# A change to a kernel

A Trainium2 kernel in Tile for eight cores. Each change is traced through the code before it is run; then its result is given, and at the end why.

## The inputs

From the reference program:

~~~python
D_MODEL = 1024
BATCH = 1
SEQ = 1024
DEPTH = 1
GRID_W = 64
CTX_LEN = 256
S5_WIDTH = D_MODEL // 2
S5_GROUP = 16
S5_GROUPS = S5_WIDTH // S5_GROUP
S5_STATE = 64
CONV_WIDTH = D_MODEL - S5_WIDTH
CONV_K = 31
MIX_WIDTH = S5_WIDTH + CONV_WIDTH
IN_COLS = S5_WIDTH + 2 * CONV_WIDTH
D_FF = 4 * D_MODEL
EPS_RMS = 1e-6
EPS_LN = 1e-5
DT_MIN = 1e-3
DT_MAX = 1e-1
kernel_name = "hybrid_s5_conformer_prefix_dit_block"
_drawn_inputs = setup_float32
def setup_float32(seed: int = 0) -> dict:
    key = jax.random.key(0)
    ks = jax.random.split(key, 26)
    f32 = jnp.float32
    G, P, H = S5_GROUPS, S5_STATE, S5_GROUP
    def nrm(k, shape, scale):
        return jax.random.normal(k, shape, f32) * scale
    return {
        'x': nrm(ks[0], (BATCH, SEQ, D_MODEL), 1.0),
        'c': nrm(ks[1], (BATCH, D_MODEL), 1.0),
        'ctx': nrm(ks[2], (BATCH, CTX_LEN, D_MODEL), 1.0),
        'c_ctx': nrm(ks[3], (D_MODEL,), 1.0),
        'ada_w': nrm(ks[4], (DEPTH, D_MODEL, 6 * D_MODEL), 0.5 * D_MODEL ** -0.5),
        'ada_b': nrm(ks[5], (DEPTH, 6 * D_MODEL), 0.01),
        'norm1_g': 1.0 + nrm(ks[6], (DEPTH, D_MODEL), 0.02),
        'w_in': nrm(ks[7], (DEPTH, D_MODEL, IN_COLS), D_MODEL ** -0.5),
        's5_lam_re': -0.5 + nrm(ks[8], (DEPTH, 2, G, P), 0.01),
        's5_lam_im': jnp.pi * jnp.arange(P, dtype=f32) + nrm(ks[9], (DEPTH, 2, G, P), 0.01),
        's5_log_dt': jax.random.uniform(ks[10], (DEPTH, 2, G), f32, math.log(DT_MIN), math.log(DT_MAX)),
        's5_b_re': nrm(ks[11], (DEPTH, 2, G, P, H), (2 * H) ** -0.5),
        's5_b_im': nrm(ks[12], (DEPTH, 2, G, P, H), (2 * H) ** -0.5),
        's5_c_re': nrm(ks[13], (DEPTH, 2, G, H, P), P ** -0.5),
        's5_c_im': nrm(ks[14], (DEPTH, 2, G, H, P), P ** -0.5),
        's5_d': nrm(ks[15], (DEPTH, G, H), 1.0),
        's5_w_glu': nrm(ks[16], (DEPTH, S5_WIDTH, S5_WIDTH), S5_WIDTH ** -0.5),
        'conv_w': nrm(ks[17], (DEPTH, CONV_K, CONV_WIDTH), CONV_K ** -0.5),
        'conv_b': nrm(ks[18], (DEPTH, CONV_WIDTH), 0.01),
        'conv_ln_g': 1.0 + nrm(ks[19], (DEPTH, CONV_WIDTH), 0.02),
        'conv_ln_b': nrm(ks[20], (DEPTH, CONV_WIDTH), 0.01),
        'w_out': nrm(ks[21], (DEPTH, MIX_WIDTH, D_MODEL), MIX_WIDTH ** -0.5),
        'norm2_g': 1.0 + nrm(ks[22], (DEPTH, D_MODEL), 0.02),
        'mlp_w1': nrm(ks[23], (DEPTH, D_MODEL, D_FF), D_MODEL ** -0.5),
        'mlp_w2': nrm(ks[24], (DEPTH, D_FF, D_MODEL), D_FF ** -0.5),
        'final_g': 1.0 + nrm(ks[25], (D_MODEL,), 0.02),
    }
def setup_float32(seed=0):
    import zlib
    import numpy as np
    out = dict(_drawn_inputs(seed))
    spreads = {}
    factors = {'ctx': 64.0,
     'c_ctx': 64.0,
     'ada_b': 3.626,
     'norm1_g': 8.0,
     's5_lam_re': 64.0,
     's5_lam_im': 34.824,
     's5_log_dt': 41.904,
     's5_b_re': 48.48,
     's5_b_im': 49.656,
     's5_c_re': 49.048,
     's5_c_im': 49.4,
     'conv_b': 30.375,
     'conv_ln_g': 30.072,
     'conv_ln_b': 58.818,
     'norm2_g': 5.96,
     'final_g': 7.992}
    for name, (base, spread) in spreads.items():
        noise = np.random.default_rng([zlib.crc32(name.encode()), seed]).standard_normal(out[name].shape)
        drawn = base * np.exp(spread * noise) if base else spread * noise
        out[name] = __import__('jax').numpy.asarray(drawn.astype(out[name].dtype))
    for name, factor in factors.items():
        out[name] = (out[name] * factor).astype(out[name].dtype)
    return out
def setup_inputs():
    return {k: jnp.asarray(v).astype(jnp.bfloat16) for k, v in setup_float32(0).items()}
~~~

## The kernel

This version passes the check below. Parts that the changes do not touch are left out, as marked.

~~~python
import math
import numpy as np
import concourse.bass as bass
from concourse import mybir
from concourse.masks import make_identity
from concourse.libnrt import PhysicalAddress, get_dma_mask_from_physical, logical_to_physical_core_id
AF = mybir.ActivationFunctionType
ALU = mybir.AluOpType
AX = mybir.AxisListType
C8 = ("core_a", "core_b", "hbm")
GRP = [list(range(8))]
NK = 80
MAGIC = 12582912.0
SPI = 3.1415925
def input_shard_spec():
    return {
        "x": (None, C8, None),
        "ctx": (None, C8, None),
        "ada_w": (None, C8, None),
        "c": (None, C8),
        "c_ctx": (C8,),
# ... lines 22 to 34 left out
def kernel(tc, ins, outs):
    nc = tc.nc
    bf, f32 = mybir.dt.bfloat16, mybir.dt.float32
    V, S, P, T = nc.vector, nc.scalar, nc.gpsimd, nc.tensor
    ld = nc.sync.dma_start
    def coll(dst, src, pat, kind="rearrange", sizes=None):
        with tc.collective(replica_groups=GRP, shared_outs=[dst], sems=1) as cc:
            (recv,) = cc.sems
            inc = cc.remote_dma_broadcast_einops(dst, src, remote_sem=recv, sizes=sizes, **{kind: pat})
            cc.wait_inc(recv, inc, acquire=[dst])
# ... lines 45 to 48 left out
    def to_partner(dst, src):
        with tc.collective(replica_groups=GRP, shared_outs=[dst], sems=2) as cc:
            slot, passed = cc.sems
            hs = cc.remote_sem_update_broadcast(passed).ins
            for arm in tc.SwitchCoreId([mybir.EngineType.Pool], n=128):
                pa, mask = target(arm, (arm.logical % 8) ^ 1)
                cc.remote_dma(dst, src, remote_sem=slot, pid=pa.pnc, routing_id=pa.rid, dma_engine_mask=mask)
            cc.wait_inc(slot, 16, acquire=[dst])
            cc.wait_inc(passed, hs.remote_sem_inc(), acquire=[dst])
    def to_root(dst, src):
        with tc.collective(replica_groups=GRP, shared_outs=[dst], sems=2) as cc:
            slot, passed = cc.sems
            hs = cc.remote_sem_update_broadcast(passed).ins
            for arm in tc.SwitchCoreId([mybir.EngineType.Pool], n=512):
                rank = arm.logical % 8
                pa, mask = target(arm, 0)
                cc.remote_dma(dst[:, rank, :], src, remote_sem=slot, pid=pa.pnc, routing_id=pa.rid, dma_engine_mask=mask)
                if rank == 0:
                    base = arm.logical - rank
                    tot = 0
                    for r in range(8):
                        ph = logical_to_physical_core_id(base + r, arm.node_id_4 & 1, trn_type="TRN2")
                        tot += bin(get_dma_mask_from_physical(ph, arm.pa.phys)).count("1")
                    cc.wait_inc(slot, tot, acquire=[dst])
            cc.wait_inc(passed, hs.remote_sem_inc(), acquire=[dst])
    with tc.sbuf_pool(name="sb", bufs=1) as sb, tc.psum_pool(name="ps", bufs=1) as pp:
        pools = {"sb": (sb, None)}
        def opened(key, side):
            m = tc.sbuf_pool(name=key, bufs=1, side=side, reuse_waits="tile")
            pools[key] = (m.__enter__(), m)
        def closed(key):
            pools.pop(key)[1].__exit__(None, None, None)
        IN = {
            "A1": "wi ada xn cxn cx aT0 aT1 aTc md1g tc_",
            "A2": "e1 e2 e3 e4 aexr aexi ET dg Cr cwr",
            "S5": "SIN COS r8 Sp gg s1 s2 tkn tk W1 WS W2 MT U V2 Vc2 Vl Vc Vh Hc cvb Yc g1 g2 Yg zs zc hz Kb",
            "W1": "w1a w1b",
            "W2": "w2",
            "L": "u0 u1 ysend yrecv yown ob hn h2 h2p",
        }
        home = {n: key for key, names in IN.items() for n in names.split()}
        def t(name, shape, dt=bf):
            key = home.get(name, "sb")
            return pools[key][0].tile(shape, dt, name=name)
        opened("A1", "left")
        opened("S5", "right")
        opened("A2", "right")
        nb = [0]
        def bank(dt=f32, tag="s", bufs=5):
            nb[0] += 1
            return pp.tile([128, 512 if dt == f32 else 1024], dt, name=f"pb{nb[0]}", tag=tag, bufs=bufs)
        def after(inst, dep):
            tc.add_manual_dep(inst.ins, dep.ins.name, mybir.DependencyInfo(mybir.DependencyClass.Sync, mybir.DependencyReason.DATA), reason="queue order")
            return inst
        def bc(ap, shape, axis):
            return ap.unsqueeze(axis).to_broadcast(shape)
        flat = lambda a: a[:].rearrange("p a h -> p (a h)")
# ... lines 106 to 109 left out
        def tt(o, a, b, op, e=V):
            return e.tensor_tensor(out=o, in0=a, in1=b, op=op)
        K17 = [128, 8, 17]
        KN = [128, 8, NK]
        ms = tc.manual_schedule()
        ms.__enter__()
        xs = t("xs", [128, 1024])
        cc_ = t("cc_", [128, 2])
        lam = t("lam", [8, 256])
        rows = t("rows", [56, 128])
        rows2 = t("rows2", [17, 128])
        dtb = t("dtb", [128, 8])
        cx = t("cx", [32, 1024])
        ada = t("ada", [128, 6144])
        wi = t("wi", [128, 8, 1536])
        Bc = t("Bc", [128, 8, 16])
        Cr = t("Cr", [64, 2, 128])
        cwr = t("cwr", [31, 128])
        dT = t("dT", [16, 4])
        wg = t("wg", [128, 4, 512])
        wo = t("wo", [128, 8, 1024])
        fg = t("fg", [128, 1024])
        wiv = ins["w_in"][0].rearrange("(k p) c -> p k c", p=128)
        vec = lambda n: ins[n][0].rearrange("(q p) -> q p", p=128)
        ncd = nc.allow_non_contiguous_dma(reason="columns")
        ncd.__enter__()
# ... lines 136 to 144 stand in the diff
        ld(out=dtb[:], in_=ins["s5_log_dt"][:].flatten().rearrange("(o n) -> o n", o=1).to_broadcast([128, 8]))
        ld(out=cx[:], in_=ins["ctx"][0])
        ld(out=wi[:, 0:4, 0:512], in_=wiv[:, 0:4, 0:512])
        ld(out=rows[0:48, :], in_=vec("ada_b"))
# ... lines 149 to 164 stand in the diff
        make_identity(nc, idn[:])
        kk = t("kk", [128, NK], f32)
        P.iota(kk[:], pattern=[[1, NK]], base=0, channel_multiplier=0, allow_small_or_imprecise_dtypes=True)
        hpi = t("hpi", [128, 1], f32)
        V.memset(hpi[:], SPI / 2)
        sgn = t("sgn", [128, 1], f32)
        V.memset(sgn[0:64], 1.0)
        V.memset(sgn[64:128], -1.0)
# ... lines 173 to 176 left out
        ips = t("ips", [128, 256])
        V.tensor_copy(out=ips[:, 0:128], in_=idn[:])
        V.tensor_copy(out=ips[:, 128:192], in_=idn[:, 64:128])
        V.tensor_scalar(out=ips[:, 192:256], in0=idn[:, 0:64], scalar1=-1.0, scalar2=None, op0=ALU.mult)
        def warm(n, src=None):
            b_ = bank(tag="w", bufs=1)
            r = jw if src is None else src
            for _ in range(n):
                T.matmul(b_[:], lhsT=jw[:, 0:128], rhs=r[:], start=True, stop=True)
# ... lines 186 to 188 left out
        junk = t("junk", [128, 1024])
        st = t("st", [128, 16], f32)
        xn = t("xn", [128, 1024])
        cxn = t("cxn", [32, 1024])
        def rstd(dst, src, n, eps, parts=128):
            V.tensor_scalar(out=dst, in0=src, scalar1=1.0 / n, scalar2=eps, op0=ALU.mult, op1=ALU.add)
            P.tensor_tensor(out=dst, in0=dst, in1=mhalf[0:parts], op=ALU.pow)
        S.activation(out=th0[:], in_=cc_[:], func=AF.Tanh, scale=0.5)
        V.scalar_tensor_tensor(out=sc[:], in0=th0[:], scalar=1.0, in1=cc_[:], op0=ALU.add, op1=ALU.mult)
        V.tensor_scalar(out=scb[:], in0=sc[:], scalar1=0.5, scalar2=None, op0=ALU.mult)
        pm = bank()
# ... lines 200 to 251 stand in the diff
        V.tensor_copy(out=col[:], in_=pr[:, 0:56])
# ... lines 253 to 258 stand in the diff
        tt(den[:], den[:], d2[:], ALU.add)
        V.reciprocal(out=den[:], in_=den[:])
        warm(4)
        m1 = t("m1", [128, 16, 2], f32)
        V.tensor_reduce(out=m1[:].rearrange("p q a -> p (q a)"), in_=md1g[:].rearrange("p r a -> p a r"), op=ALU.add, axis=AX.X)
        tt(m1[:], m1[:], bc(col[:, 0:16], [128, 16, 2], 2), ALU.add)
        sc1 = t("sc1", [128, 8, 2], f32)
        V.scalar_tensor_tensor(out=sc1[:], in0=m1[:, 8:16, :], scalar=1.0, in1=bc(col[:, 48:56], [128, 8, 2], 2), op0=ALU.add, op1=ALU.mult)
        aT = [t(f"aT{i}", [128, 4, 128]) for i in range(2)]
        aTk = lambda k: aT[k // 4][:, k % 4, :]
        aTc = t("aTc", [128, 8, 32])
        for k in range(8):
            b_, o = where(k)
            src = b_[:, 128 * o:128 * o + 128]
            if k < 6:
# ... lines 274 to 279 stand in the diff
        tc_ = t("tc_", [128, 8, 32], f32)
        tt(tc_[:], pac[:, 0:256].rearrange("p (k n) -> p k n", k=8), sc1[:, :, 1:2].to_broadcast([128, 8, 32]), ALU.mult)
        tt(aTc[:], tc_[:], m1[:, 0:8, 1:2].to_broadcast([128, 8, 32]), ALU.add)
        are, aim = sm(K17), sm(K17)
        tt(are[:], mg[:], pcs[:], ALU.mult)
        tt(aim[:], mg[:], psn[:], ALU.mult)
# ... lines 286 to 310 stand in the diff
        tt(fim[:], a1i, lre, ALU.mult)
        tt(fre[:], nre[:], lre, ALU.mult)
        tt(u2[:], nre[:], lim, ALU.mult)
        tt(fre[:], fre[:], u1[:], ALU.add)
        tt(fim[:], fim[:], u2[:], ALU.subtract)
        tt(fre[:], fre[:], den[:], ALU.mult)
# ... lines 317 to 343 stand in the diff
        tt(q1[:], Bc[:], bc(fre[:], B3, 2), ALU.mult)
        tt(q2[:], Bsw[:], bc(fim[:], B3, 2), ALU.mult)
        tt(Bb[:, :, 0:16], q1[:], q2[:], ALU.add)
# ... lines 347 to 355 stand in the diff
        dg = t("dg", [128, 31, 128])
        e3, e4 = t("e3", X4), t("e4", X4)
        WS = t("WS", [128, 8, 2, 256])
        E4 = [128, 4, 16, 16]
        SIN = t("SIN", KN, f32)
        COS = t("COS", KN, f32)
        r8 = t("r8", KN, f32)
        def et(d):
            g4 = slice(4 * d, 4 * d + 4)
            tt(e1[:, g4, 0:16], aexr[:, g4, d:d + 16], bc(Bb[:, g4, 0:16], E4, 2), ALU.mult)
            tt(e2[:, g4, 0:16], aexi[:, g4, d:d + 16], bc(Bbs[:, g4], E4, 2), ALU.mult)
            tt(ET[:, g4], e1[:, g4, 0:16], e2[:, g4, 0:16], ALU.add)
        def ws(d, es):
            for gd in range(4 * d, 4 * d + 4):
                b_ = bank()
                for b in range(2):
                    T.matmul(b_[:, 256 * b:256 * b + 256], lhsT=ET[:, gd, 8 - 8 * b:16 - 8 * b].rearrange("p s h -> p (s h)"), rhs=ips[:], start=True, stop=True)
                dst = WS[:, gd].rearrange("p a b -> p (a b)")
                if es[gd % 4] == "S":
# ... lines 375 to 401 stand in the diff
        S.copy(out=U[:, :, 160:192], in_=puc[:, 0:128].rearrange("p (g c) -> p g c", g=4))
        hz = t("hz", [128, 8, 64])
        i_hz = V.scalar_tensor_tensor(out=hz[:].rearrange("p s f -> p (s f)"), in0=tg[:], scalar=1.0, in1=pv[:], op0=ALU.add, op1=ALU.mult)
        Vh = t("Vh", [128, 8, 64])
# ... lines 406 to 419 stand in the diff
        def smm(d):
            bs = bank(), bank()
            for w in range(2):
                for g in range(4):
                    for b in range(2):
                        rhs = U[:, g, b:160:2] if d == 0 else U[:, g, 190 + b:30 + b:-2]
                        T.matmul(bs[w][:, NK * g:NK * g + NK], lhsT=WS[:, 4 * d + g, b, 128 * w:128 * w + 128], rhs=rhs, start=(b == 0), stop=(b == 1))
            return bs
        def scan(d, bs):
            g4 = slice(4 * d, 4 * d + 4)
            fl = lambda a: a[:, g4].rearrange("p a c -> p (a c)")
            tt(fl(s1), bs[0][:, 0:4 * NK], fl(COS), ALU.mult)
            tt(fl(s2), bs[1][:, 0:4 * NK], fl(SIN), ALU.mult)
            tt(fl(Sp), fl(s1), fl(s2), ALU.add)
            V.tensor_tensor_scan(out=fl(gg), data0=fl(r8), data1=fl(Sp), initial=0.0, op0=ALU.mult, op1=ALU.add)
            cs = slice(15, 79) if d == 0 else slice(78, 14, -1)
# ... lines 436 to 446 stand in the diff
            o = pk[32 * g:32 * g + 32]
            tp = dict(tile_position=(0, 32 * g))
            l0, l1 = Bb[:, g, :], Bb[:, 4 + g, :]
            T.matmul(o[:, 256:496], lhsT=l0, rhs=W1[:, g, 1:16, :], start=True, stop=True, **tp)
            T.matmul(o[:, 0:240], lhsT=l1, rhs=W1[:, 4 + g, 1:16, :], start=True, stop=True, **tp)
            T.matmul(o[:, 240:256], lhsT=l0, rhs=W1[:, g, 0, :], start=True, stop=False, **tp)
            T.matmul(o[:, 240:256], lhsT=l1, rhs=W1[:, 4 + g, 16, :], start=False, stop=False, **tp)
            T.matmul(o[:, 240:256], lhsT=dD[:, g, :], rhs=idn[:, 0:16], start=False, stop=True, **tp)
        Kb = t("Kb", [128, 496])
# ... lines 456 to 492 stand in the diff
        Hc = t("Hc", [128, 4, 128])
        S.copy(out=Hc[:].rearrange("p a b -> p (a b)"), in_=phc[:, 0:512])
        W2 = t("W2", [128, 8, 256])
        def w2mm(q):
            b_ = bank()
            for i in range(2):
                gd = 2 * q + i
# ... lines 500 to 515 stand in the diff
            for i in range(2):
                g = 2 * q + i
                o = py[0:64, 256 * i:256 * i + 256]
                T.matmul(o, lhsT=g1[:, g, :], rhs=W1[:, g, 1:17, :], start=True, stop=False)
                T.matmul(o, lhsT=g2[:, g, :], rhs=W2[:, g, :], start=False, stop=False)
                T.matmul(o, lhsT=g1[:, 4 + g, :], rhs=W1[:, 4 + g, 0:16, :], start=False, stop=False)
                T.matmul(o, lhsT=g2[:, 4 + g, :], rhs=W2[:, 4 + g, :], start=False, stop=False)
                T.matmul(o, lhsT=U[:, g, 32:160:2], rhs=MT[:, g, 128:384], start=False, stop=False)
                T.matmul(o, lhsT=U[:, g, 33:160:2], rhs=MT[:, g, 0:256], start=False, stop=True)
# ... lines 525 to 556 stand in the diff
        V.bn_stats(out=bst[:], in_=Tcf)
        V.bn_aggr(out=mv[:], in_=bst[:])
# ... lines 559 to 602 stand in the diff
        for k in range(8):
            T.transpose(ph[k // 4][:, 128 * (k % 4):128 * (k % 4) + 128], hn[:, 128 * k:128 * k + 128], idn[:])
        for k in range(4):
# ... lines 606 to 611 stand in the diff
            us.append(u)
            for q in range(4):
                b_ = bank()
                for i in range(4):
                    f = 4 * q + i
                    for k in range(8):
                        T.matmul(b_[:, 128 * i:128 * i + 128], lhsT=w1[f // 8][:, k, 128 * (f % 8):128 * (f % 8) + 128], rhs=src[:, k, :], start=(k == 0), stop=(k == 7))
                ra = pools["L"][0].tile([128, 512], bf, name=f"ur{who}{q}", tag="ur", bufs=2)[:]
                S.activation(out=ra, in_=b_[:], func=AF.Relu)
# ... lines 621 to 624 left out
        for who in (1, 0):
            bb = [bank(tag="acc", bufs=2) for _ in range(2)]
# ... lines 627 to 629 left out
            for h in range(2):
                hs = slice(512 * h, 512 * h + 512)
                if who == 1:
                    S.copy(out=ysend[:, hs], in_=bb[h][:])
                else:
                    V.tensor_tensor(out=yown[:, hs], in0=bb[h][:], in1=yrecv[:, hs], op=ALU.add)
            if who == 1:
                to_partner(yrecv[:], ysend[:])
        V.tensor_tensor(out=yown[:], in0=yown[:], in1=G2[:], op=ALU.mult)
        V.tensor_tensor(out=h_[:], in0=h_[:], in1=yown[:], op=ALU.add)
        S.activation(out=junk[:], in_=h_[:], func=AF.Square, accum_out=st[:, 8:9])
        rstd(st[:, 9:10], st[:, 8:9], 1024, 1e-6)
        ob = t("ob", [128, 1024])
        V.scalar_tensor_tensor(out=ob[:], in0=h_[:], scalar=st[:, 9:10], in1=fg[:], op0=ALU.mult, op1=ALU.mult)
        F = w1[0][:].rearrange("p a b -> p (a b)")[:, 0:8192].rearrange("p (d f) -> p d f", d=8)
        to_root(F, ob[:])
        for d in range(8):
            ld(out=outs[0][0][128 * d:128 * d + 128], in_=F[:, d, :])
        closed("L")
        closed("W1")
        closed("W2")
        closed("S5")
        ms.__exit__(None, None, None)
~~~

## The check

Each version is built for the chip and then run in the instruction-level simulator with its race detector on. The run must end, and the outputs must be finite and agree with the reference within bounds. A version can fail by a data race, a semaphore race, a deadlock, NaN or inf, wrong values, a read of memory that it has not written, or a refusal by the build. The simulator fills memory that was never written with NaN and refuses most reads of bytes that still belong to an earlier tile. Tile gives a tile its slot at its first write; tiles of one tag take their slots in the order in which the code first writes them, while other ready work may be reordered; a deadlock over slots is found when the kernel is built.

## Change 1, to the kernel above

~~~diff
--- before.py
+++ after.py
@@ -136,9 +136,10 @@
         w1v = ins["mlp_w1"][0].rearrange("(k p) f -> p k f", p=128)
         wov = ins["w_out"][0].rearrange("(k p) c -> p k c", p=128)
         w2v = ins["mlp_w2"][0].rearrange("(k p) c -> p k c", p=128)
-        S.dma_start(out=ada[:, 0:2048], in_=ins["ada_w"][0][:, 0:2048])
+        S.dma_start(out=cc_[:, 1:2], in_=ins["c_ctx"].rearrange("(p o) -> p o", o=1))
         ld(out=cc_[:, 0:1], in_=ins["c"][0].rearrange("(p o) -> p o", o=1))
-        ld(out=cc_[:, 1:2], in_=ins["c_ctx"].rearrange("(p o) -> p o", o=1))
+        for h in range(2):
+            ld(out=ada[:, 1024 * h:1024 * h + 1024], in_=ins["ada_w"][0][:, 1024 * h:1024 * h + 1024])
         ld(out=xs[:], in_=ins["x"][0])
         ld(out=lam[:, 0:64], in_=ins["s5_lam_re"][0].rearrange("d g p -> (d g) p"))
         ld(out=lam[:, 128:192], in_=ins["s5_lam_im"][0].rearrange("d g p -> (d g) p"))
@@ -149,16 +150,18 @@
         ld(out=rows[48:56, :], in_=vec("norm1_g"))
         ld(out=Bc[0:64], in_=ins["s5_b_re"][0].rearrange("d g p h -> p (d g) h"))
         ld(out=Bc[64:128], in_=ins["s5_b_im"][0].rearrange("d g p h -> p (d g) h"))
-        l_wis = ld(out=wi[:, 4:8, 0:512], in_=wiv[:, 4:8, 0:512])
         ld(out=Cr[:, :, 0:64], in_=ins["s5_c_re"][0].rearrange("d g h p -> (g h) d p"))
         ld(out=Cr[:, :, 64:128], in_=ins["s5_c_im"][0].rearrange("d g h p -> (g h) d p"))
         ld(out=cwr[:, 0:64], in_=ins["conv_w"][0])
-        for h in range(2):
-            l_ = ld(out=wi[:, 4 * h:4 * h + 4, 1024:1536], in_=wiv[:, 4 * h:4 * h + 4, 1024:1536])
+        l_wis = ld(out=wi[:, 4:8, 0:512], in_=wiv[:, 4:8, 0:512])
+        for c0 in (1024, 512):
+            for h in range(2):
+                ld(out=wi[:, 4 * h:4 * h + 4, c0:c0 + 512], in_=wiv[:, 4 * h:4 * h + 4, c0:c0 + 512])
         P.dma_start(out=dT[:], in_=ins["s5_d"][0].rearrange("g h -> h g"))
         th0 = t("th0", [128, 2], f32)
         mhalf = t("mhalf", [128, 1], f32)
         V.memset(mhalf[:], -0.5)
+        S.activation(out=th0[:, 0:1], in_=mhalf[:], func=AF.Tanh)
         jw = t("jw", [128, 512])
         V.memset(jw[:], 0.0)
         idn = t("idn", [128, 128])
@@ -200,52 +203,52 @@
         for q in range(16):
             T.matmul(pm[:, 2 * q:2 * q + 2], lhsT=ada[:, 128 * q:128 * q + 128], rhs=scb[:], start=True, stop=True)
         dt_ = sm()
-        S.activation(out=dt_[:], in_=dtb[:], func=AF.Exp)
         md1 = t("md1", [128, 32], f32)
         md1g = t("md1g", [128, 8, 32], f32)
         i_md1 = V.tensor_copy(out=md1[:], in_=pm[:, 0:32])
         after(l_wis, i_md1)
         coll(md1g[:], md1[:], "R p a -> S p R a", kind="repeat")
+        S.activation(out=junk[:, 0:512], in_=xs[:, 0:512], func=AF.Square, accum_out=st[:, 0:1])
+        S.activation(out=dt_[:], in_=dtb[:], func=AF.Exp)
+        V.scalar_tensor_tensor(out=junk[:, 512:1024], in0=xs[:, 512:1024], scalar=1.0, in1=xs[:, 512:1024], op0=ALU.mult, op1=ALU.mult, accum_out=st[:, 10:11])
         V.tensor_copy(out=lam[:, 64:128], in_=lam[:, 0:64])
         V.tensor_copy(out=lam[:, 192:256], in_=lam[:, 128:192])
         prl = bank(bf)
         for q in range(2):
             T.transpose(prl[:, 8 * q:8 * q + 8], lam[:, 128 * q:128 * q + 128], idn[0:8, 0:8])
         warm(6)
-        S.activation(out=junk[:], in_=xs[:], func=AF.Square, accum_out=st[:, 0:1])
-        S.activation(out=junk[0:32], in_=cx[:], func=AF.Square, accum_out=st[0:32, 1:2])
+        S.activation(out=cxn[:], in_=cx[:], func=AF.Square, accum_out=st[0:32, 1:2])
         lcol = t("lcol", [128, 16], f32)
         V.tensor_copy(out=lcol[:], in_=prl[:, 0:16])
+        tt(st[:, 0:1], st[:, 0:1], st[:, 10:11], ALU.add)
+        rstd(st[:, 2:3], st[:, 0:1], 1024, 1e-6)
         lre, lim = lcol[:, 0:8], lcol[:, 8:16]
         lrd, th = sm(), sm()
         tt(lrd[:], lre, dt_[:], ALU.mult)
         tt(th[:], lim, dt_[:], ALU.mult)
         mg = sm(K17)
         tt(mg[:], bc(lrd[:], K17, 2), bc(kk[:, 0:17], K17, 1), ALU.mult)
+        V.tensor_scalar(out=xn[:], in0=xs[:], scalar1=st[:, 2:3], scalar2=None, op0=ALU.mult)
         V.tensor_scalar(out=th[:], in0=th[:], scalar1=1.0 / (2 * math.pi), scalar2=None, op0=ALU.mult)
         S.activation(out=mg[:], in_=mg[:], func=AF.Exp)
-        rstd(st[:, 2:3], st[:, 0:1], 1024, 1e-6)
         def reduce_turns(x, tmp, e=V):
             e.tensor_scalar(out=tmp, in0=x, scalar1=MAGIC, scalar2=MAGIC, op0=ALU.add, op1=ALU.subtract)
             tt(x, x, tmp, ALU.subtract, e)
         pt, ptn = sm(K17), sm(K17)
         tt(pt[:], bc(th[:], K17, 2), bc(kk[:, 0:17], K17, 1), ALU.mult)
         reduce_turns(pt[:], ptn[:])
-        V.tensor_scalar(out=xn[:], in0=xs[:], scalar1=st[:, 2:3], scalar2=None, op0=ALU.mult)
         pa_ = [bank(bf), bank(bf)]
         where = lambda k: (pa_[0], k) if k < 6 else (pa_[1], k - 6)
         for k in range(8):
             b_, o = where(k)
             T.transpose(b_[:, 128 * o:128 * o + 128], xn[:, 128 * k:128 * k + 128], idn[:])
         psn, pcs, pab = sm(K17), sm(K17), sm(K17)
-        S.activation(out=psn[:], in_=pt[:], func=AF.Sin, scale=2 * SPI)
-        S.activation(out=pab[:], in_=pt[:], func=AF.Abs)
-        S.activation(out=pcs[:], in_=pab[:], func=AF.Sin, scale=-2 * SPI, bias=hpi[:])
         rstd(st[0:32, 3:4], st[0:32, 1:2], 1024, 1e-6, 32)
         V.tensor_scalar(out=cxn[:], in0=cx[:], scalar1=st[0:32, 3:4], scalar2=None, op0=ALU.mult)
         s1, s2 = t("s1", KN, f32), t("s2", KN, f32)
         tk, tkn = s1, s2
         tt(tk[:], pt[:, :, 16:17].to_broadcast(KN), bc(kk[:], KN, 1), ALU.mult, P)
+        reduce_turns(tk[:], tkn[:], P)
         pr = bank(bf)
         T.transpose(pr[:, 0:56], rows[0:56], idn[0:56, 0:56])
         col = t("col", [128, 56], f32)
@@ -253,6 +256,14 @@
         pac = bank(bf)
         for k in range(8):
             T.transpose(pac[:, 32 * k:32 * k + 32], cxn[:, 128 * k:128 * k + 128], idn[0:32, 0:32])
+        pbc = bank()
+        T.matmul(pbc[:, 0:128], lhsT=ips[:, 128:256], rhs=flat(Bc), start=True, stop=True)
+        pc = bank(bf)
+        for d in range(2):
+            T.transpose(pc[:, 64 * d:64 * d + 64], Cr[:, d, :], idn[0:64, 0:64])
+        prw = bank(bf)
+        V.tensor_copy(out=cwr[:, 64:128], in_=cwr[:, 0:64])
+        T.transpose(prw[:, 0:31], cwr[:], idn[0:31, 0:31])
         den, d2, nre, fre, fim, u1, u2 = sm(), sm(), sm(), sm(), sm(), sm(), sm()
         tt(den[:], lre, lre, ALU.mult)
         tt(d2[:], lim, lim, ALU.mult)
@@ -274,6 +285,15 @@
                 V.tensor_scalar(out=aTk(k), in0=src, scalar1=sc1[:, k, 0:1], scalar2=m1[:, k, 0:1], op0=ALU.mult, op1=ALU.add)
             else:
                 S.activation(out=aTk(k), in_=src, func=AF.Identity, scale=sc1[:, k, 0:1], bias=m1[:, k, 0:1])
+        S.activation(out=psn[:], in_=pt[:], func=AF.Sin, scale=2 * SPI)
+        S.activation(out=pab[:], in_=pt[:], func=AF.Abs)
+        S.activation(out=pcs[:], in_=pab[:], func=AF.Sin, scale=-2 * SPI, bias=hpi[:])
+        Bsw = t("Bsw", [128, 8, 16])
+        S.activation(out=flat(Bsw), in_=pbc[:, 0:128], func=AF.Copy, scale=-1.0)
+        Cc = t("Cc", [128, 8, 16])
+        S.activation(out=flat(Cc), in_=pc[:, 0:128], func=AF.Copy, scale=sgn[:])
+        cw = t("cw", [128, 31])
+        S.copy(out=cw[:], in_=prw[:, 0:31])
         pz = bank()
         for i, k in enumerate((0, 1, 2, 3, 4, 6, 5, 7)):
             T.matmul(pz[:], lhsT=aTk(k), rhs=wi[:, k, 0:512], start=(i == 0), stop=(i == 7))
@@ -286,25 +306,16 @@
         X4 = [128, 8, 17, 16]
         H4 = [128, 4, 17, 16]
         aexr, aexi = t("aexr", X4), t("aexi", X4)
-        S.copy(out=aexr[:, 0:4], in_=bc(are[:, 0:4], H4, 3))
         P.tensor_copy(out=aexi[:, 0:4], in_=bc(aim[:, 0:4], H4, 3))
         zs = t("zs", [128, 8, 64])
-        i_zs = V.tensor_copy(out=zs[:].rearrange("p s f -> p (s f)"), in_=pz[:])
+        i_zs = S.copy(out=zs[:].rearrange("p s f -> p (s f)"), in_=pz[:])
+        S.copy(out=aexr[:, 0:4], in_=bc(are[:, 0:4], H4, 3))
         Vl = t("Vl", [128, 8, 64])
         coll(Vl[:], zs[:], "R (c j) S f -> S (R c) j f", sizes={"j": 8})
-        S.copy(out=aexr[:, 4:8], in_=bc(are[:, 4:8, ::-1], H4, 3))
         P.tensor_copy(out=aexi[:, 4:8], in_=bc(aim[:, 4:8, ::-1], H4, 3))
         pzc = bank()
         for k in range(8):
             T.matmul(pzc[0:32, :], lhsT=aTc[:, k, :], rhs=wi[:, k, 0:512], start=(k == 0), stop=(k == 7))
-        pbc = bank()
-        T.matmul(pbc[:, 0:128], lhsT=ips[:, 128:256], rhs=flat(Bc), start=True, stop=True)
-        pc = bank(bf)
-        for d in range(2):
-            T.transpose(pc[:, 64 * d:64 * d + 64], Cr[:, d, :], idn[0:64, 0:64])
-        prw = bank(bf)
-        V.tensor_copy(out=cwr[:, 64:128], in_=cwr[:, 0:64])
-        T.transpose(prw[:, 0:31], cwr[:], idn[0:31, 0:31])
         a1i = aim[:, :, 1]
         V.tensor_scalar(out=nre[:], in0=are[:, :, 1], scalar1=1.0, scalar2=None, op0=ALU.subtract)
         tt(u1[:], a1i, lim, ALU.mult)
@@ -317,27 +328,23 @@
         tt(fim[:], fim[:], den[:], ALU.mult)
         zc = t("zc", [32, 8, 64])
         i_zc = S.copy(out=zc[:].rearrange("p s f -> p (s f)"), in_=pzc[0:32, :])
+        pcs2 = bank()
+        T.matmul(pcs2[:, 0:128], lhsT=ips[:, 128:256], rhs=flat(Cc), start=True, stop=True)
+        Csw = t("Csw", [128, 8, 16])
         Vc = t("Vc", [32, 8, 64])
-        Bsw = t("Bsw", [128, 8, 16])
-        V.tensor_scalar(out=flat(Bsw), in0=pbc[:, 0:128], scalar1=-1.0, scalar2=None, op0=ALU.mult)
-        Cc = t("Cc", [128, 8, 16])
-        V.tensor_scalar(out=flat(Cc), in0=pc[:, 0:128], scalar1=sgn[:], scalar2=None, op0=ALU.mult)
-        cw = t("cw", [128, 31])
-        V.tensor_copy(out=cw[:], in_=prw[:, 0:31])
         coll(Vc[:], zc[:], "R (c j) S f -> S (R c) j f", sizes={"j": 8})
         pg, pv = bank(tag="acc", bufs=2), bank(tag="acc", bufs=2)
         for k in range(8):
             T.matmul(pg[:], lhsT=aTk(k), rhs=wi[:, k, 1024:1536], start=(k == 0), stop=(k == 7))
-        for h in range(2):
-            l_ = ld(out=wi[:, 4 * h:4 * h + 4, 512:1024], in_=wiv[:, 4 * h:4 * h + 4, 512:1024])
-            after(l_, (i_zs, i_zc)[h])
         ld(out=rows2[0:4, :], in_=vec("conv_ln_g"))
         ld(out=rows2[4:8, :], in_=vec("conv_ln_b"))
         ld(out=rows2[8:9, 0:64], in_=ins["conv_b"][:])
         ld(out=rows2[8:9, 64:128], in_=ins["conv_b"][:])
         ld(out=rows2[9:17, :], in_=vec("norm2_g"))
         for h in range(4):
-            ld(out=ada[:, 2048 + 1024 * h:3072 + 1024 * h], in_=ins["ada_w"][0][:, 2048 + 1024 * h:3072 + 1024 * h])
+            l_ = ld(out=ada[:, 2048 + 1024 * h:3072 + 1024 * h], in_=ins["ada_w"][0][:, 2048 + 1024 * h:3072 + 1024 * h])
+            if h == 0:
+                after(l_, i_zc)
         B3 = [128, 8, 16]
         q1, q2, q3, q4 = sm(B3), sm(B3), sm(B3), sm(B3)
         Bbs = t("Bbs", B3)
@@ -347,9 +354,6 @@
         tt(q3[:], Bsw[:], bc(fre[:], B3, 2), ALU.mult)
         tt(q4[:], Bc[:], bc(fim[:], B3, 2), ALU.mult)
         tt(Bbs[:], q3[:], q4[:], ALU.subtract)
-        reduce_turns(tk[:], tkn[:])
-        pcs2 = bank()
-        T.matmul(pcs2[:, 0:128], lhsT=ips[:, 128:256], rhs=flat(Cc), start=True, stop=True)
         ET = t("ET", [128, 8, 16, 16])
         W1 = t("W1", X4)
         e1, e2 = t("e1", X4), t("e2", X4)
@@ -375,27 +379,30 @@
                     S.copy(out=dst, in_=b_[:])
                 else:
                     V.tensor_copy(out=dst, in_=b_[:])
+        S.activation(out=SIN[:], in_=tk[:], func=AF.Sin, scale=2 * SPI)
+        S.copy(out=aexr[:, 4:8], in_=bc(are[:, 4:8, ::-1], H4, 3))
+        V.scalar_tensor_tensor(out=tk[:], in0=tk[:], scalar=-1.0, in1=tk[:], op0=ALU.mult, op1=ALU.max)
+        S.copy(out=flat(Csw), in_=pcs2[:, 0:128])
         for d in range(2):
             P.tensor_tensor(out=e3[:, 4 * d:4 * d + 4], in0=aexr[:, 4 * d:4 * d + 4], in1=bc(Cc[:, 4 * d:4 * d + 4], H4, 2), op=ALU.mult)
-        S.activation(out=SIN[:], in_=tk[:], func=AF.Sin, scale=2 * SPI)
-        S.activation(out=tk[:], in_=tk[:], func=AF.Abs)
         S.activation(out=COS[:], in_=tk[:], func=AF.Sin, scale=-2 * SPI, bias=hpi[:])
         S.activation(out=th0[:, 0:1], in_=mhalf[:], func=AF.Gelu_apprx_tanh)
         tg = t("tg", [128, 512])
         S.activation(out=tg[:], in_=pg[:], func=AF.Tanh, scale=0.5)
         et(0)
+        ws(0, "SVSV")
         V2 = t("V2", [128, 4, 8, 16])
         Vc2 = t("Vc2", [32, 4, 8, 16])
         V.tensor_copy(out=V2[:, :, ::-1, :].rearrange("p g j h -> p j g h"), in_=Vl[:].rearrange("p j (g h) -> p j g h", g=4))
         V.tensor_copy(out=Vc2[:, :, ::-1, :].rearrange("p g j h -> p j g h"), in_=Vc[:].rearrange("p j (g h) -> p j g h", g=4))
-        for k in range(8):
-            T.matmul(pv[:], lhsT=aTk(k), rhs=wi[:, k, 512:1024], start=(k == 0), stop=(k == 7))
-        ws(0, "SSVS")
         pu, puc = bank(bf), bank(bf)
         for g in range(4):
             T.transpose(pu[:, 128 * g:128 * g + 128], V2[:, g].rearrange("p j h -> p (j h)"), idn[:])
         for g in range(4):
             T.transpose(puc[:, 32 * g:32 * g + 32], Vc2[:, g].rearrange("p j h -> p (j h)"), idn[0:32, 0:32])
+        for k in range(8):
+            T.matmul(pv[:], lhsT=aTk(k), rhs=wi[:, k, 512:1024], start=(k == 0), stop=(k == 7))
+        tt(e4[:], aexi[:], bc(Csw[:], X4, 2), ALU.mult)
         U = t("U", [128, 4, 192])
         V.tensor_copy(out=U[:, :, 32:160], in_=pu[:, 0:512].rearrange("p (g c) -> p g c", g=4))
         S.copy(out=U[:, :, 0:32], in_=puc[:, 0:128].rearrange("p (g c) -> p g c", g=4))
@@ -406,14 +413,8 @@
         coll(Vh[:], hz[:], "R (c j) S f -> S (R c) j f", sizes={"j": 8})
         for h in range(2):
             P.affine_select(out=dg[:, 16 * h:16 + 15 * h], in_=bc(cw[:, 16 * h:16 + 15 * h], [128, 16 - h, 128], 2), pattern=[[0, 16 - h], [-1, 128]], compare_op=ALU.is_equal, fill=0.0, base=0, channel_multiplier=1)
+        tt(W1[:], e3[:], e4[:], ALU.add)
         et(1)
-        ws(1, "SSSS")
-        S.copy(out=r8[:], in_=mg[:, :, 16:17].to_broadcast(KN))
-        V.memset(r8[:, :, 0:1], 0.0)
-        Csw = t("Csw", [128, 8, 16])
-        V.tensor_copy(out=flat(Csw), in_=pcs2[:, 0:128])
-        tt(e4[:], aexi[:], bc(Csw[:], X4, 2), ALU.mult)
-        tt(W1[:], e3[:], e4[:], ALU.add)
         Sp = t("Sp", KN, f32)
         gg = t("gg", KN, f32)
         g1, g2 = t("g1", [128, 8, 64]), t("g2", [128, 8, 64])
@@ -436,11 +437,8 @@
             tt(g2[:, g4], gg[:, g4, cs], SIN[:, g4, cs], ALU.mult, P)
             tt(g1[:, g4], gg[:, g4, cs], COS[:, g4, cs], ALU.mult)
         bs0 = smm(0)
-        scan(0, bs0)
-        prc = bank(bf)
-        T.transpose(prc[:, 0:17], rows2[:], idn[0:17, 0:17])
-        lcl = t("lcl", [128, 17], f32)
-        V.tensor_copy(out=lcl[:], in_=prc[:, 0:17])
+        S.copy(out=r8[:], in_=mg[:, :, 16:17].to_broadcast(KN))
+        V.memset(r8[:, :, 0:1], 0.0)
         tt(dD[0:16], bc(idn[0:16, 0:32], [16, 4, 32], 1), bc(dT[:], [16, 4, 32], 2), ALU.mult)
         pk = bank()
         for g in range(4):
@@ -456,37 +454,46 @@
         i_kb = S.copy(out=Kb[:], in_=pk[:, 0:496])
         kd = nc.dram_tensor("kdram", [128, 496], bf)
         S.dma_start(out=kd[:, :], in_=Kb[:])
-        bs1 = smm(1)
+        scan(0, bs0)
         pm2 = bank()
         for q in range(32):
             T.matmul(pm2[:, q:q + 1], lhsT=ada[:, 2048 + 128 * q:2176 + 128 * q], rhs=scb[:, 0:1], start=True, stop=True)
-        scan(1, bs1)
         md2 = t("md2", [128, 32], f32)
-        i_md2 = V.tensor_copy(out=md2[:], in_=pm2[:, 0:32])
+        i_md2 = S.copy(out=md2[:], in_=pm2[:, 0:32])
         md2g = t("md2g", [128, 8, 32], f32)
         coll(md2g[:], md2[:], "R p a -> S p R a", kind="repeat")
-        ld(out=wg[:], in_=ins["s5_w_glu"][0].rearrange("(k p) c -> p k c", p=128))
+        ws(1, "SSSS")
+        prc = bank(bf)
+        T.transpose(prc[:, 0:17], rows2[:], idn[0:17, 0:17])
+        lcl = t("lcl", [128, 17], f32)
+        V.tensor_copy(out=lcl[:], in_=prc[:, 0:17])
+        lch = t("lch", [128, 8], f32)
+        V.tensor_scalar(out=lch[:], in0=lcl[:, 0:8], scalar1=0.5, scalar2=None, op0=ALU.mult)
+        closed("A1")
+        opened("W1", "left")
+        w1 = [t("w1a", [128, 8, 1024]), t("w1b", [128, 8, 1024])]
+        def w1load(q, n=256):
+            c = n * q
+            return ld(out=w1[c // 1024][:, :, c % 1024:c % 1024 + n], in_=w1v[:, :, c:c + n])
+        paced = []
+        def pace(l_):
+            if len(paced) >= 2:
+                after(l_, paced[-2])
+            paced.append(l_)
+        for h in range(2):
+            pace(ld(out=wg[:, 2 * h:2 * h + 2], in_=ins["s5_w_glu"][0].rearrange("(k p) c -> p k c", p=128)[:, 2 * h:2 * h + 2]))
+        after(paced[0], i_hz)
+        for q in range(8):
+            pace(ld(out=wo[:, q, :], in_=wov[:, q, :]))
+        for q in range(2):
+            pace(w1load(q, 128))
         MT = t("MT", [128, 4, 384])
         for g in range(4):
             src = kd[32 * g:32 * g + 16, 0:384]
             src = bass.AP(tensor=src.tensor, offset=src.offset, ap=[[16, 8], [496, 16], [1, 384]])
             ld(out=MT[:, g, :], in_=src)
-        closed("A1")
-        opened("W1", "left")
-        w1 = [t("w1a", [128, 8, 1024]), t("w1b", [128, 8, 1024])]
-        def w1load(q):
-            return ld(out=w1[q // 4][:, :, 256 * (q % 4):256 * (q % 4) + 256], in_=w1v[:, :, 256 * q:256 * q + 256])
-        paced = []
-        def pace(l_):
-            if len(paced) >= 2:
-                after(l_, paced[-2])
-            paced.append(l_)
-        for q in range(4):
-            pace(ld(out=wo[:, 2 * q:2 * q + 2, :], in_=wov[:, 2 * q:2 * q + 2, :]))
-        pace(ld(out=fg[:], in_=ins["final_g"].rearrange("(o n) -> o n", o=1).to_broadcast([128, 1024])))
-        for q in range(8):
-            pace(w1load(q))
-        ncd.__exit__(None, None, None)
+        for q in range(2, 10):
+            pace(w1load(q, 128))
         phc = bank(bf)
         for q in range(4):
             T.transpose(phc[:, 128 * q:128 * q + 128], Vh[:, 2 * q:2 * q + 2, :].rearrange("p j f -> p (j f)"), idn[:])
@@ -500,16 +507,37 @@
                 w0 = 1 if gd < 4 else 0
                 T.matmul(b_[:, 256 * i:256 * i + 256], lhsT=ips[:, 128:256], rhs=W1[:, gd, w0:w0 + 16, :], start=True, stop=True)
             S.copy(out=W2[:, 2 * q:2 * q + 2].rearrange("p a t -> p (a t)"), in_=b_[:])
-        for q in range(4):
-            w2mm(q)
         pcv = bank(tag="acc", bufs=2)
         pcv3 = pcv[:].rearrange("p (a b) -> p a b", a=4)
         taps = [0] + [o for m in range(1, 16) for o in (m, -m)]
-        for i, o in enumerate(taps):
+        def tap(i):
+            o = taps[i]
             r0, n = max(0, -o), 16 - abs(o)
             T.matmul(pcv3[:, :, 8 * r0:8 * (r0 + n)], lhsT=dg[:, o + 15, :], rhs=Hc[:, :, 8 * (r0 + o):8 * (r0 + o + n)], start=(i == 0), stop=(i == 30))
+        bs1 = smm(1)
+        for i in range(16):
+            tap(i)
+        for q in range(4):
+            w2mm(q)
+        for i in range(16, 31):
+            tap(i)
         cvb = t("cvb", [128, 4, 128])
         i_cvb = S.activation(out=cvb[:].rearrange("p a b -> p (a b)"), in_=pcv[:], func=AF.Identity, scale=0.5, bias=lcl[:, 8:9])
+        scan(1, bs1)
+        pct = bank(bf)
+        for q in range(4):
+            T.transpose(pct[:, 128 * q:128 * q + 128], cvb[:, q, :], idn[:])
+        Yc = t("Yc", [128, 8, 64])
+        i_yc = V.tensor_copy(out=Yc[:].rearrange("p j f -> p (j f)"), in_=pct[:, 0:512])
+        Tc = t("Tc", [128, 8, 64])
+        coll(Tc[:], Yc[:], "R (S c) j f -> S (c j) R f", sizes={"j": 8})
+        m2 = t("m2", [128, 32], f32)
+        V.tensor_reduce(out=m2[:], in_=md2g[:].rearrange("p r a -> p a r"), op=ALU.add, axis=AX.X)
+        tt(m2[:], m2[:], col[:, 16:48], ALU.add)
+        sc2 = t("sc2", [128, 8], f32)
+        V.scalar_tensor_tensor(out=sc2[:], in0=m2[:, 16:24], scalar=1.0, in1=lcl[:, 9:17], op0=ALU.add, op1=ALU.mult)
+        m2b = t("m2b", [128, 32])
+        V.tensor_copy(out=m2b[:], in_=m2[:])
         Yg = t("Yg", [64, 16, 64])
         for q in range(2):
             py = bank()
@@ -525,32 +553,33 @@
             i_yg = S.activation(out=Yg[:, :, 32 * q:32 * q + 32].rearrange("p t (g h) -> p g t h", g=2), in_=py[0:64].rearrange("p (g t h) -> p g t h", g=2, t=16), func=AF.Gelu_apprx_tanh)
         Tt = t("Tt", [128, 8, 64])
         coll(Tt[:], Yg[:], "R (S c) j f -> S (c j) R f", sizes={"j": 16})
-        pct = bank(bf)
-        for q in range(4):
-            T.transpose(pct[:, 128 * q:128 * q + 128], cvb[:, q, :], idn[:])
-        Yc = t("Yc", [128, 8, 64])
-        i_yc = V.tensor_copy(out=Yc[:].rearrange("p j f -> p (j f)"), in_=pct[:, 0:512])
-        Tc = t("Tc", [128, 8, 64])
-        coll(Tc[:], Yc[:], "R (S c) j f -> S (c j) R f", sizes={"j": 8})
         closed("A2")
         opened("W2", "right")
         w2 = t("w2", [128, 16, 1024])
+        for q in range(5, 8):
+            pace(w1load(q))
+        pace(ld(out=fg[:], in_=ins["final_g"].rearrange("(o n) -> o n", o=1).to_broadcast([128, 1024])))
         for q in range(8):
             pace(ld(out=w2[:, 2 * q:2 * q + 2, :], in_=w2v[:, 2 * q:2 * q + 2, :]))
-        m2 = t("m2", [128, 32], f32)
-        V.tensor_reduce(out=m2[:], in_=md2g[:].rearrange("p r a -> p a r"), op=ALU.add, axis=AX.X)
-        tt(m2[:], m2[:], col[:, 16:48], ALU.add)
-        sc2 = t("sc2", [128, 8], f32)
-        V.scalar_tensor_tensor(out=sc2[:], in0=m2[:, 16:24], scalar=1.0, in1=lcl[:, 9:17], op0=ALU.add, op1=ALU.mult)
-        m2b = t("m2b", [128, 32])
-        V.tensor_copy(out=m2b[:], in_=m2[:])
+        ncd.__exit__(None, None, None)
         G1, G2 = t("G1", [128, 1024]), t("G2", [128, 1024])
-        for dst, base, f in ((G1, 0, 0.5), (G2, 24, 1.0)):
+        for dst, base, f in ((G1, 0, 0.5),):
             for h in range(2):
                 b_ = bank()
                 for k in range(4):
                     T.matmul(b_[:, 128 * k:128 * k + 128], lhsT=m2b[:, base + 4 * h + k:base + 4 * h + k + 1].to_broadcast([128, 128]), rhs=idn[:], start=True, stop=True)
                 S.activation(out=dst[:, 512 * h:512 * h + 512], in_=b_[:], func=AF.Copy, scale=f)
+        for k in range(8):
+            tt(wo[:, k, :], wo[:, k, :], G1[:], ALU.mult)
+        po = [bank(tag="acc", bufs=2) for _ in range(2)]
+        for h in range(2):
+            T.matmul(po[h][:], lhsT=idn[:], rhs=xs[:, 512 * h:512 * h + 512], start=True, stop=False)
+        def proj(ks, last):
+            for h in range(2):
+                for k in ks:
+                    T.matmul(po[h][:], lhsT=mix[:, k, :], rhs=wo[:, k, 512 * h:512 * h + 512], start=False, stop=(last and k == ks[-1]))
+        mix = t("mix", [128, 8, 128])
+        flt = lambda a, lo, hi: a[:, lo:hi, :].rearrange("p a b -> p (a b)")
         Tcf = Tc[:].rearrange("p r f -> p (r f)")
         bst = t("bst", [128, 6], f32)
         mv = t("mv", [128, 2], f32)
@@ -559,44 +588,41 @@
         rstd(st[:, 4:5], mv[:, 1:2], 1, 1e-5)
         cn = t("cn", [128, 512])
         V.tensor_scalar(out=cn[:], in0=Tcf, scalar1=mv[:, 0:1], scalar2=st[:, 4:5], op0=ALU.subtract, op1=ALU.mult)
-        pcb = bank(bf)
+        pcb = [bank(bf), bank(bf)]
         for c in range(4):
-            T.transpose(pcb[:, 128 * c:128 * c + 128], cn[:, 128 * c:128 * c + 128], idn[:])
-        mix = t("mix", [128, 8, 128])
+            for b_ in pcb:
+                T.transpose(b_[:, 128 * c:128 * c + 128], cn[:, 128 * c:128 * c + 128], idn[:])
         lnv, lnt = t("lnv", [128, 4, 128]), t("lnt", [128, 4, 128])
         for c in range(4):
-            V.tensor_scalar(out=lnv[:, c, :], in0=pcb[:, 128 * c:128 * c + 128], scalar1=lcl[:, c:c + 1], scalar2=lcl[:, 4 + c:5 + c], op0=ALU.mult, op1=ALU.add)
-        S.activation(out=lnt[:], in_=lnv[:], func=AF.Tanh, scale=0.5)
-        V.scalar_tensor_tensor(out=mix[:, 4:8, :].rearrange("p a b -> p (a b)"), in0=lnt[:].rearrange("p a b -> p (a b)"), scalar=1.0,
-                               in1=lnv[:].rearrange("p a b -> p (a b)"), op0=ALU.add, op1=ALU.mult)
+            S.activation(out=lnt[:, c, :], in_=pcb[1][:, 128 * c:128 * c + 128], func=AF.Tanh, scale=lch[:, c:c + 1], bias=lch[:, 4 + c:5 + c])
+            V.tensor_scalar(out=lnv[:, c, :], in0=pcb[0][:, 128 * c:128 * c + 128], scalar1=lcl[:, c:c + 1], scalar2=lcl[:, 4 + c:5 + c], op0=ALU.mult, op1=ALU.add)
+        for c in (0, 2):
+            V.scalar_tensor_tensor(out=flt(mix, 4 + c, 6 + c), in0=flt(lnt, c, c + 2), scalar=1.0, in1=flt(lnv, c, c + 2), op0=ALU.add, op1=ALU.mult)
         pgt = bank(bf)
         Tf = Tt[:].rearrange("p r f -> p (r f)")
         for c in range(4):
             T.transpose(pgt[:, 128 * c:128 * c + 128], Tf[:, 128 * c:128 * c + 128], idn[:])
         gT = t("gT", [128, 4, 128])
-        V.tensor_copy(out=gT[:].rearrange("p a b -> p (a b)"), in_=pgt[:, 0:512])
-        pq = bank()
+        S.copy(out=gT[:].rearrange("p a b -> p (a b)"), in_=pgt[:, 0:512])
+        pq = [bank(), bank()]
         for c in range(4):
             for k in range(4):
-                T.matmul(pq[:, 128 * c:128 * c + 128], lhsT=wg[:, k, 128 * c:128 * c + 128], rhs=gT[:, k, :], start=(k == 0), stop=(k == 3))
+                T.matmul(pq[c // 2][:, 128 * (c % 2):128 * (c % 2) + 128], lhsT=wg[:, k, 128 * c:128 * c + 128], rhs=gT[:, k, :], start=(k == 0), stop=(k == 3))
+        proj((4, 5, 6, 7), False)
         tq = t("tq", [128, 4, 128])
-        S.activation(out=tq[:].rearrange("p a b -> p (a b)"), in_=pq[:], func=AF.Tanh, scale=0.5)
-        V.scalar_tensor_tensor(out=mix[:, 0:4, :].rearrange("p a b -> p (a b)"), in0=tq[:].rearrange("p a b -> p (a b)"), scalar=1.0,
-                               in1=gT[:].rearrange("p a b -> p (a b)"), op0=ALU.add, op1=ALU.mult)
+        for c in (0, 2):
+            S.activation(out=flt(tq, c, c + 2), in_=pq[c // 2][:, 0:256], func=AF.Tanh, scale=0.5)
+            V.scalar_tensor_tensor(out=flt(mix, c, c + 2), in0=flt(tq, c, c + 2), scalar=1.0, in1=flt(gT, c, c + 2), op0=ALU.add, op1=ALU.mult)
         opened("L", "left")
+        proj((0, 1, 2, 3), True)
         h_ = t("h_", [128, 1024], f32)
-        for h in range(2):
-            b_ = bank()
-            for i, k in enumerate((4, 5, 6, 7, 0, 1, 2, 3)):
-                T.matmul(b_[:], lhsT=mix[:, k, :], rhs=wo[:, k, 512 * h:512 * h + 512], start=(i == 0), stop=(i == 7))
-            hs = h_[:, 512 * h:512 * h + 512]
-            V.tensor_tensor(out=hs, in0=b_[:], in1=G1[:, 512 * h:512 * h + 512], op=ALU.mult)
-            V.tensor_tensor(out=hs, in0=hs, in1=xs[:, 512 * h:512 * h + 512], op=ALU.add)
-            S.activation(out=junk[:, 512 * h:512 * h + 512], in_=hs, func=AF.Square, accum_out=st[:, 5 + h:6 + h])
+        S.activation(out=junk[:, 0:512], in_=po[0][:], func=AF.Square, accum_out=st[:, 5:6])
+        S.activation(out=junk[:, 512:1024], in_=po[1][:], func=AF.Square, accum_out=st[:, 6:7])
         V.tensor_tensor(out=st[:, 5:6], in0=st[:, 5:6], in1=st[:, 6:7], op=ALU.add)
         rstd(st[:, 7:8], st[:, 5:6], 1024, 1e-6)
         hn = t("hn", [128, 1024])
-        V.tensor_scalar(out=hn[:], in0=h_[:], scalar1=st[:, 7:8], scalar2=None, op0=ALU.mult)
+        V.tensor_scalar(out=hn[:, 0:512], in0=po[0][:], scalar1=st[:, 7:8], scalar2=None, op0=ALU.mult)
+        S.activation(out=hn[:, 512:1024], in_=po[1][:], func=AF.Copy, scale=st[:, 7:8])
         ph = [bank(bf), bank(bf)]
         h2a = t("h2", [128, 8, 128])
         h2p = t("h2p", [128, 8, 128])
@@ -606,6 +632,13 @@
             V.tensor_scalar(out=h2a[:, k, :], in0=ph[0][:, 128 * k:128 * k + 128], scalar1=sc2[:, k:k + 1], scalar2=m2[:, 8 + k:9 + k], op0=ALU.mult, op1=ALU.add)
             i_h2 = S.activation(out=h2a[:, 4 + k, :], in_=ph[1][:, 128 * k:128 * k + 128], func=AF.Identity, scale=sc2[:, 4 + k:5 + k], bias=m2[:, 12 + k:13 + k])
         to_partner(h2p[:], h2a[:])
+        V.tensor_copy(out=h_[:, 0:512], in_=po[0][:])
+        S.copy(out=h_[:, 512:1024], in_=po[1][:])
+        for h in range(2):
+            b_ = bank()
+            for k in range(4):
+                T.matmul(b_[:, 128 * k:128 * k + 128], lhsT=m2b[:, 24 + 4 * h + k:25 + 4 * h + k].to_broadcast([128, 128]), rhs=idn[:], start=True, stop=True)
+            S.copy(out=G2[:, 512 * h:512 * h + 512], in_=b_[:])
         us = []
         for who, src in ((0, h2a), (1, h2p)):
             u = t(f"u{who}", [128, 16, 128])
~~~

### Trace

1. Hunks, in order.
 - Loads: `cc_[:, 1:2]` moves to the S queue. `ada` columns 0:2048 go to SP in halves. `l_wis` moves behind `Cr` and `cwr`. `wi` columns 512:1024 load early. A Tanh on `th0` is added.
 - Front: the Square of `xs` is split over S and V, with new `st[:, 10:11]`. `cxn` becomes scratch for the Square of `cx`. `reduce_turns(tk, tkn, P)` is added.
 - `pbc`, `pc`, `prw` (tag `s`, 5 slots) move ahead of the `aT` loop, and their readers go to S after it.
 - `zs` is copied by S. `pcs2`/`Csw` move earlier, and the abs of `tk` goes to V. `ws`, `W1`, `et(1)`, `r8`, `smm(1)`, `scan(1)`, `lcl` are reordered; `lch` is new.
 - `closed("A1")` moves earlier; the paced loads are regrouped; the taps are split around `w2mm`. The `Tc` collective now precedes `Tt`.
 - Tail: `wo` is scaled by `G1`, and `po` (two `acc` banks) holds x plus the projection. `pcb` and `pq` become two banks each, `hn` comes from `po`, and `G2` moves later.

2. SP order. `after(l_wis, i_md1)` blocks every load behind `l_wis` until the copy of `pm`. That copy needs `ada` columns 0:2048, `cc_`, `scb`: both `ada` halves and `cc_[:, 0:1]` precede `l_wis`, and the other column is on S. V needs nothing from behind `l_wis` before `i_md1`. The V copies of `lam` and `cwr` also use loads in front of it. No cycle.

3. Front statistics. S writes `junk[:, 0:512]`, V writes `junk[:, 512:1024]`: disjoint. `tt(st[:, 0:1], ..., st[:, 10:11], ALU.add)` comes before `rstd` reads column 0. Column 10 is inside `[128, 16]` and has no other printed user. All of `cxn` is rewritten by V before the `pac` transposes. The preloading Tanh reads `mhalf` after its memset.

4. Slots of tag `s`, five in all. First writes in code order: `pm`, `prl`, `pa_[0]`, `pa_[1]`, `pr`, `pac`, `pbc`, `pc`, `prw`. `pm` ends at `i_md1`, `prl` at `lcol`, `pr` at `col`. At the first transpose into `prw`, five tiles have readers still ahead in the text: `pa_[0]` and `pa_[1]` (the `aT` loop), `pac` (`tc_`), `pbc` (`Bsw`), `pc` (`Cc`). `prw` is the sixth. Does PE then wait for something that waits on PE?

5. For `prw` to go on, one of the five must end. `pa_[0]` ends with the V reads for k = 0..5. They need `sc1` and `m1`, hence `md1g` and `col`. `col` comes from `pr`, transposed before `pbc`; `md1g` comes from `md1`, long before. Printed V work between the `cwr` copy and k = 5 is `den`, `reciprocal`, `m1`, `sc1`: none reads a PE result issued after `prw`. S reads k = 6, 7 from `pa_[1]`, also complete. So V frees `pa_[0]` while PE stands at `prw`; then `warm(4)` and `pz` follow. Six tiles overlap in the text, but each engine's own order leaves no cycle. An emission in one strict global order would stop here; the statement that other ready work may be reordered speaks against that.

6. Then `pz`: live are `pac`, `pbc`, `pc`, `prw`, `pz`, five. S reads `pbc`, `pc`, `prw` in the lines before. `pzc` and `pcs2` follow after releases. `pcs2` ends at S `Csw`, ahead of all `ws(0)` copies on S.

7. Tables. `tk` is `s1`: P writes and reduces it, S makes `SIN`, V takes max(-x, x), S makes `COS`. All are tracked tiles in code order, so the WAR on `tk` is kept. `e3` for d = 1 reads `aexr[:, 4:8]`, which S writes two lines before. `e4` reads `Csw` after its S copy. `W1` precedes `pk`; `r8` and its memset precede `scan(0)`.

8. Mid slots: `bs0` (2), `pk`, `pm2` make four live; `scan(0)` stands before `pm2` in the text. `ws(1)` cycles through S copies. Later `bs1` (2) plus one `w2mm` bank at a time, with `scan(1)` after `cvb`. V reaches `scan(1)` without needing `pct`. Tag `acc`: `pg` ends at `tg`, `pv` at `i_hz`, `pcv` at `cvb`, then `po[0]` and `po[1]`; the next `bb` pair waits for the `h_` copies. No cycle.

9. Accumulation flags. The Trainium skill (PSUM page) says that a first matmul clears the written-bits of its whole bank on the 32-partition quadrants that it writes. Taps 0..15, `w2mm`, then taps 16..30 interleave, but `pcv` and `b_` are different banks, and only i = 0 starts `pcv`. `po[h]` starts with `idn` times `xs`, continues with k = 4..7, ends with k = 0..3, stop at k = 3. `pq`, `pgt`, `pcb` lie elsewhere. Sums survive.

10. Bank conflicts. S reads `pcb[1]` and V reads `pcb[0]`; both Squares are on S; `hn` takes `po[0]` by V and `po[1]` by S. The reads of the two engines that can run at the same time are in separate banks, which meets that page's rule.

11. Pools. The last A1 users are `wi` in the `pv` matmuls and `ada` in `pm2`; both precede `closed("A1")`. A2's `dg`, `ET`, `e*`, `aexr` all end before `closed("A2")`. Partner writes into `h2p` (in L) come after the `Tt` exchange, whose data every core sends after its own `pm2`. `Tc` and `Tt` keep one order on all cores; their destinations are singly named tiles.

12. Load coverage. `w1load(q, 128)` for q = 0..9 covers 0..1279; q = 5, 6, 7 at 256 cover 1280..2047; c = 1280 lands in `w1[1]` at 256. `wo` loads eight rows, `wg` two halves. `after(paced[0], i_hz)` needs `pv`, whose `wi` columns are loaded far earlier. `MT` waits for `kd`, written from `Kb`; nothing in that chain needs a later load.

13. Arithmetic. tanh(0.5(g·cn+b)) equals Tanh with `lch` scale and bias, since `lch` is half of `lcl`. `G1` carries 0.5 against the doubled `mix`, and is applied to the columns of `wo`, the output columns: x + G1·(mix·wo) stays equal, with one extra bf16 rounding of about 0.4 %. `G2` keeps factor 1, and `h_` is copied from `po` before the final add. Copy with a per-partition scale (`sgn`, `st`) fits the skill's pointer operands on ScalarE.

14. Weighing. No race, unwritten read or wrong index was found. The riskiest new access is the sixth `s` bank, `prw`; the `aT` line reading `src` from `pa_[0]`, independent of `prw`, closes it. A build-time slot deadlock remains the main doubt, extra rounding second. The forecast is a pass.

Verdict before the run: it passes the check (chance of passing: 66 in 100).

### Result

The version passed the check.

## Why change 1 passed

A near version read memory that it had not written, or went out of bounds:

~~~text
concourse.bass_interp.WorkerFailure: Worker process crashed during simulation: 3 (exit code 1), 5 (exit code 1), 6 (exit code 1), 7 (exit code 1), 8 (exit code 1)
Worker 3 raised RuntimeError: Attempt to read data for sbuf tensor aexr_352 (id: 71) accessed memory that's uninitialized
(The other workers' errors are in this exception's `raised`, and on stderr.)
~~~

From that version to this one:

~~~diff
--- before.py
+++ after.py
@@ -380,10 +380,10 @@
                 else:
                     V.tensor_copy(out=dst, in_=b_[:])
-        for d in range(2):
-            P.tensor_tensor(out=e3[:, 4 * d:4 * d + 4], in0=aexr[:, 4 * d:4 * d + 4], in1=bc(Cc[:, 4 * d:4 * d + 4], H4, 2), op=ALU.mult)
         S.activation(out=SIN[:], in_=tk[:], func=AF.Sin, scale=2 * SPI)
         S.copy(out=aexr[:, 4:8], in_=bc(are[:, 4:8, ::-1], H4, 3))
         V.scalar_tensor_tensor(out=tk[:], in0=tk[:], scalar=-1.0, in1=tk[:], op0=ALU.mult, op1=ALU.max)
         S.copy(out=flat(Csw), in_=pcs2[:, 0:128])
+        for d in range(2):
+            P.tensor_tensor(out=e3[:, 4 * d:4 * d + 4], in0=aexr[:, 4 * d:4 * d + 4], in1=bc(Cc[:, 4 * d:4 * d + 4], H4, 2), op=ALU.mult)
         S.activation(out=COS[:], in_=tk[:], func=AF.Sin, scale=-2 * SPI, bias=hpi[:])
         S.activation(out=th0[:, 0:1], in_=mhalf[:], func=AF.Gelu_apprx_tanh)
~~~

The easiest place to break is `e3`. Hunk 6 removes `S.copy(out=aexr[:, 4:8], ...)` from its early place, and hunk 9 puts it behind `SIN`. In the Pool loop, `d = 1` reads `aexr[:, 4:8]`, and no other printed line writes that half. The old kernel was safe because the copy stood well before the loop.

The near version kept the loop ahead of the moved copy. Its message names `aexr_352` as uninitialized. The `d = 0` half had been written by the earlier `S.copy(out=aexr[:, 0:4], ...)`, and of the four lines that the loop moves past in the diff only the copy into `aexr[:, 4:8]` touches that tile, so the pair is the `d = 1` product and the late copy, although the message names the tensor and not the instruction. Tile orders a read behind writes already traced. A write traced later can only be held behind that read, so no wait could have saved it.

Here the loop stands below the copy, so Pool waits for ScalarE's write. `W1` and `pk` then get a fully written `e3`. The rule comes from the code order and Tile's dependency tracking; the message confirms the read.

The trace in hindsight. The forecast was right. Step 7 decided the exposed place: it paired `e3` for `d = 1` with the ScalarE copy of `aexr[:, 4:8]`. Its "two lines before" is false: the copy stands three lines above `for d in range(2):` and four above the Pool instruction.

The final step ranked `prw` as the riskiest access, while the near version failed at `aexr`. The pass settles the doubt about a slot deadlock with six overlapping `s` tiles, which step 5 closed partly on the stated freedom to reorder. It also settles, for the simulator, the extra rounding from scaling `wo`. Neither the chip nor other inputs were run.

To carry over. When a change moves a partial tile write later, list every read of that part on all engines and check that each still stands below the write in the code. Tile makes no wait for a writer traced after its reader.
